# A change to a kernel

A Trainium2 kernel in raw Bass. Each change is traced through the code before it is run; then its result is given, and at the end why.

## The inputs

From the reference program:

~~~python
D_MODEL = 2048
BATCH = 1
SEQ = 1024
DEPTH = 1
MIX_WIDTH = D_MODEL
LRU_WIDTH = MIX_WIDTH // 2
LRU_BLOCKS = 8
LRU_BLOCK_DIM = LRU_WIDTH // LRU_BLOCKS
CONV_WIDTH = 4
LRU_C = 8.0
ATT_WIDTH = MIX_WIDTH - LRU_WIDTH
ATT_HEADS = 8
HEAD_DIM = ATT_WIDTH // ATT_HEADS
KV_LATENT = 256
IDX_HEADS = 16
IDX_DIM = 64
INDEX_TOPK = 256
Q_BLOCK = 128
REL_BUCKETS = 32
REL_MAX_DIST = 128
EPS = 1e-6
IN_SIZES = (
    LRU_WIDTH,
    LRU_WIDTH,
    ATT_HEADS * HEAD_DIM,
    KV_LATENT,
    ATT_WIDTH,
    IDX_HEADS * IDX_DIM,
    IDX_DIM,
    IDX_HEADS,
)
IN_COLS = sum(IN_SIZES)
IN_SPLITS = tuple(int(v) for v in np.cumsum(IN_SIZES)[:-1])
kernel_name = "hymba_rglru_dsa_hybrid"
_drawn_inputs = setup_inputs
def setup_inputs(seed: int = 0) -> dict:
    key = jax.random.key(seed)
    ks = jax.random.split(key, 20)
    f32 = jnp.float32
    nrm = lambda k, shape, scale: jax.random.normal(k, shape, f32) * scale
    a0 = jax.random.uniform(ks[9], (DEPTH, LRU_WIDTH), f32, 0.9, 0.999)
    s0 = a0 ** (1.0 / LRU_C)
    lam = jnp.log(s0) - jnp.log1p(-s0)
    return {
        "x": nrm(ks[0], (BATCH, SEQ, D_MODEL), 1.0),
        "norm_g": 1.0 + nrm(ks[1], (DEPTH, D_MODEL), 0.02),
        "w_in": nrm(ks[2], (DEPTH, D_MODEL, IN_COLS), D_MODEL ** -0.5),
        "conv_w": nrm(ks[3], (DEPTH, CONV_WIDTH, LRU_WIDTH), CONV_WIDTH ** -0.5),
        "conv_b": nrm(ks[4], (DEPTH, LRU_WIDTH), 0.01),
        "lru_wa": nrm(ks[5], (DEPTH, LRU_BLOCKS, LRU_BLOCK_DIM, LRU_BLOCK_DIM), LRU_BLOCK_DIM ** -0.5),
        "lru_ba": nrm(ks[6], (DEPTH, LRU_WIDTH), 0.01),
        "lru_wx": nrm(ks[7], (DEPTH, LRU_BLOCKS, LRU_BLOCK_DIM, LRU_BLOCK_DIM), LRU_BLOCK_DIM ** -0.5),
        "lru_bx": nrm(ks[8], (DEPTH, LRU_WIDTH), 0.01),
        "lru_lambda": lam,
        "ckv_norm_g": 1.0 + nrm(ks[10], (DEPTH, KV_LATENT), 0.02),
        "idx_k_norm_g": 1.0 + nrm(ks[11], (DEPTH, IDX_DIM), 0.02),
        "idx_k_norm_b": nrm(ks[12], (DEPTH, IDX_DIM), 0.01),
        "w_uk": nrm(ks[13], (DEPTH, ATT_HEADS, HEAD_DIM, KV_LATENT), HEAD_DIM ** -0.5),
        "w_uv": nrm(ks[14], (DEPTH, ATT_HEADS, KV_LATENT, HEAD_DIM), KV_LATENT ** -0.5),
        "w_out": nrm(ks[15], (DEPTH, MIX_WIDTH, D_MODEL), MIX_WIDTH ** -0.5),
        "rel_bias": nrm(ks[16], (REL_BUCKETS, ATT_HEADS), 0.5),
        "final_norm_g": 1.0 + nrm(ks[17], (D_MODEL,), 0.02),
    }
def setup_inputs(seed=0):
    import zlib
    import numpy as np
    out = dict(_drawn_inputs(seed))
    spreads = {}
    factors = {'norm_g': 4.841,
     'conv_b': 10.77,
     'lru_ba': 64.0,
     'lru_bx': 64.0,
     'ckv_norm_g': 8.0,
     'idx_k_norm_g': 8.0,
     'idx_k_norm_b': 8.0,
     'final_norm_g': 8.002}
    for name, (base, spread) in spreads.items():
        noise = np.random.default_rng([zlib.crc32(name.encode()), seed]).standard_normal(out[name].shape)
        drawn = base * np.exp(spread * noise) if base else spread * noise
        out[name] = __import__('jax').numpy.asarray(drawn.astype(out[name].dtype))
    for name, factor in factors.items():
        out[name] = (out[name] * factor).astype(out[name].dtype)
    return out
~~~

## The kernel

This version passes the check below. Parts that the changes do not touch are left out, as marked.

~~~python
import math
from contextlib import ExitStack
import concourse.bass as bass
from concourse import mybir
F32 = mybir.dt.float32
F32R = mybir.dt.float32r
BF16 = mybir.dt.bfloat16
ALU = mybir.AluOpType
ACT = mybir.ActivationFunctionType
AX = mybir.AxisListType
ds = bass.ds
P = 128
D = 2048
S = 1024
KT = D // P
QB = S // P
LRU = 1024
G = LRU // P
CONV = 4
NH = 8
HD = 128
C = 256
CT = C // P
IH = 16
ID = 64
TOPK = 256
BUCKETS = 32
MAX_DIST = 128
EPS = 1e-6
NT = 512
COL_XA, COL_GA, COL_Q, COL_CKV, COL_GB, COL_QI, COL_KI = 0, 1024, 2048, 3072, 3328, 4352, 5376
KW = ID + IH
PIECES = 4
PK = KT // PIECES
T_KW, T_C, T_QI, T_LRU, T_ATT = 0, 1, 3, 11, 27
TILES = 43
PARS = (CONV + 4) * G + CT + 2
XB = 4
AHEAD = 3
FIRST_SCORED = TOPK // P
UNITS = 2 * (QB - FIRST_SCORED)
SKIP = FIRST_SCORED * P
IXN = (S - SKIP) // 2
ALL_TOKENS = [(0, 0, NT), (NT, NT, NT)]
IX_TOKENS = [(0, SKIP, IXN), (NT, SKIP + IXN, IXN)]
FULL = sum((q + 1) * P for q in range(QB))
OFF = [P * q * (q + 1) // 2 for q in range(QB)]
SCORED = FULL - OFF[FIRST_SCORED]
NEG = -3.0e38
TAKEN = -3.38e38
BIG = 1.0e30
ROUNDS = TOPK // 8
BR = 3 * P
COPIES = P // NH
OC = 512
OCH = D // OC
OPK = 2
OP = KT // OPK
HALF_T = 4
CHUNKS = 2 * OCH
def off(q):
    return OFF[q] - OFF[FIRST_SCORED]
class Tally:
    def __init__(self, sem):
        self.sem, self.base, self.n = sem, 0, 0
    def did(self, ins):
        ins.then_inc(self.sem, 1)
        self.n += 1
        return self.base + self.n
    def now(self):
        return self.base + self.n
    def enter(self, i, per):
        self.start, self.per = self.base + self.n, per
        self.base, self.n = self.start + i * per, 0
    def leave(self, count):
        assert self.n == self.per, (self.n, self.per)
        self.base, self.n = self.start + count * self.per, 0
def layer(nc, a, out):
    x, w_in, w_out = a["x"][0], a["w_in"][0], a["w_out"][0]
    yl_d = nc.dram_tensor("y_lru_dram", [G, P, S], F32).ap()
    q_d = nc.dram_tensor("q_dram", [NH, P, S], F32).ap()
    gate_d = nc.dram_tensor("gate_dram", [NH, P, S], F32).ap()
    c_d = nc.dram_tensor("c_dram", [CT, P, S], F32).ap()
    wk_d = nc.dram_tensor("wuk_dram", [NH, P, CT, HD], F32).ap()
    bias_h = nc.dram_tensor("bias_rows", [NH, P * BR], F32)
    bias_d = bias_h.ap()
    ctx = ExitStack()
    with ctx:
        def sem(name):
            return ctx.enter_context(nc.semaphore(name))
        def alloc(stack):
            return lambda name, shape, dt=F32: stack.enter_context(nc.sbuf_tensor(name, shape, dt))
        sb = alloc(ctx)
        hT_hi = sb("hT_hi", [P, KT, S], F32R)
        hT_lo = sb("hT_lo", [P, KT, S], F32R)
        ident = sb("ident", [P, P])
        causal = sb("causal", [P, P])
        par_t = sb("par_t", [P, PARS])
        conv_w = par_t[:, 0:CONV * G].rearrange("p (j g) -> p j g", g=G)
        lru_p = par_t[:, CONV * G:(CONV + 4) * G].rearrange("p (k g) -> p k g", g=G)
        c_g = par_t[:, PARS - 4:PARS - 2]
        k_gb = par_t[0:ID, PARS - 2:PARS]
        decay = sb("decay", [P, 2, G])
        sp_t = sb("sp_t", [P, 5, G])
        eps = sb("eps", [P, 1])
        pause = sb("pause", [P, 1])
        stat = sb("stat", [P, 3 * XB])
        w_nat = sb("w_nat", [P, QB, IH])
        g_col = sb("g_col", [P, KT])
        sums = sb("sums", [P, QB, 3])
        sb("line_pad", [P, 8])
        ph = ExitStack()
        sbp = alloc(ph)
        w_raw = sbp("w_raw", [P, PIECES, PK, P])
        w_hi = sbp("w_hi", [P, PIECES, PK, P], F32R)
        w_lo = sbp("w_lo", [P, PIECES, PK, P], F32R)
        p0 = ExitStack()
        s0 = alloc(p0)
        xin = s0("xin", [P, XB, D])
        kw_hi = s0("kw_hi", [P, KT, KW], F32R)
        kw_lo = s0("kw_lo", [P, KT, KW], F32R)
        junk = s0("junk", [P, D], BF16)
        par_rows = s0("par_rows", [PARS, P])
        g_rows = s0("g_rows", [KT, P])
        onehot = s0("onehot", [BUCKETS, BR])
        rel = s0("rel", [BUCKETS, NH])
        rel_wide = s0("rel_wide", [BUCKETS, NH, COPIES])
        bias_sb = s0("bias_sb", [NH * COPIES, BR])
        p0.close()
        scores = sbp("scores", [P, SCORED])
        pb = ExitStack()
        sB = alloc(pb)
        ki_hi = sB("ki_hi", [P, S], F32R)
        ki_lo = sB("ki_lo", [P, S], F32R)
        pa = ExitStack()
        sA = alloc(pa)
        kw_sb = sA("kw_sb", [KW, S])
        k_t = sA("k_t", [ID, S])
        c_sb = sA("c_sb", [P, CT, S])
        c_sq = sA("c_sq", [P, CT, S])
        c_rs = sA("c_rs", [P, S])
        ones_k = sA("ones_k", [ID, ID])
        ones_c = sA("ones_c", [P, P])
        pa.close()
        stack_a1 = sB("stack_a1", [P, S], F32R)
        stack_b1 = sB("stack_b1", [P, S], F32R)
# ... lines 147 to 149 left out
        stack_a, stack_b = [stack_a0, stack_a1], [stack_b0, stack_b1]
        pb.close()
        pc = ExitStack()
        sC = alloc(pc)
        rg = sC("rg", [P, S])
        pu = ExitStack()
        xc_lo = alloc(pu)("xc_lo", [P, S], F32R)
        pu.close()
        av = sC("av", [P, S])
        ig = sC("ig", [P, S])
        pu = ExitStack()
        sU = alloc(pu)
        wuk = sU("wuk", [P, NH, C])
        wuk_t0 = sU("wuk_t0", [P, NH * CT // 2, HD])
        pu.close()
        pu = ExitStack()
        wuk_t1 = alloc(pu)("wuk_t1", [P, NH * CT // 2, HD])
        pu.close()
        wuk_t = [wuk_t0, wuk_t1]
        xc = sC("xc", [P, S])
        pu = ExitStack()
        xc_hi = alloc(pu)("xc_hi", [P, S], F32R)
        pu.close()
        th = sC("th", [P, S])
        sg = sC("sg", [P, S])
        w_gates = sC("w_gates", [P, 2, P])
        mask_at = 4 * (3 * PIECES * PK * P + SCORED + 6 * S + 2 * P)
        mask = sC("mask", [P, FULL], BF16)
        top8 = sC("top8", [P, QB, 8])
        wg_hi = sC("wg_hi", [P, 2, P], F32R)
        wg_lo = sC("wg_lo", [P, 2, P], F32R)
        pc.close()
        ph.close()
        ph = ExitStack()
        s3 = alloc(ph)
        c_t = s3("c_t", [P, CT, S])
        kT = [s3(f"kT{i}", [P, S]) for i in range(2)]
        vN = [s3(f"vN{i}", [P, QB, HD]) for i in range(2)]
        prob_sb = s3("prob_sb", [P, (8 + 7 + 6) * P])
        pT0 = s3("pT0", [P, 6, 2 * P])
        pT1 = s3("pT1", [P, 8, 2 * P])
        qT1 = s3("qT1", [P, S])
        qT0 = s3("qT0", [P, S])
        qT = [qT0, qT1]
        gate = s3("gate", [P, 2, 2 * P])
        wk = s3("wk", [P, CT, HD])
        wk_lo = s3("wk_lo", [P, CT, HD], F32R)
        wv = [s3(f"wv{i}", [P, CT, HD]) for i in range(2)]
        tb = [s3(f"tb{i}", [P, 2 * P]) for i in range(2)]
        yf = s3("yf", [P, 2 * P])
        before = 4 * (CT * S + 6 * S + 21 * P + 14 * 2 * P + 4 * P + 4 * CT * HD + 4 * P + 2 * P)
        assert before == mask_at
        s3("mask_kept", [P, FULL], BF16)
        yl_raw = s3("yl_raw", [P, NT])
        wk_hi = s3("wk_hi", [P, CT, HD], F32R)
        pT = [pT0, pT1]
        ph.close()
        ph = ExitStack()
        s4 = alloc(ph)
        wo_raw = s4("wo_raw", [P, 4, OPK, OC])
        gf_bc = s4("gf_bc", [P, D])
        wo_lo = s4("wo_lo", [P, 2, OPK, OC], F32R)
        res01 = s4("res01", [P, 2, D])
        s4("wo_pad", [P, P])
        wo_hi = s4("wo_hi", [P, 2, OPK, OC], F32R)
        res23 = s4("res23", [P, 2, D])
        res = [res01[:, 0, :], res01[:, 1, :], res23[:, 0, :], res23[:, 1, :]]
        junk4 = s4("junk4", [P, OC], BF16)
        ssq = s4("ssq", [P, HALF_T, OCH])
        fstat = s4("fstat", [P, 3, HALF_T])
        ph.close()
        latent = slice(G - CT, G)
        c_hi, c_lo = hT_hi[:, latent, :], hT_lo[:, latent, :]
        PS = [ctx.enter_context(nc.psum_tensor(f"ps{i}", [P, S], F32)) for i in range(4)]
        PJ, X = PS[0:2], PS[2:4]
        PROB_AT = [15 * P, 16 * P, 18 * P, 8 * P, 0, 15 * P, 8 * P, 0]
        prob = [prob_sb[:, PROB_AT[q]:PROB_AT[q] + (q + 1) * P] for q in range(QB)]
        LG = [PS[0][:, 0:NT], PS[0][:, NT:S], PS[1][:, 0:NT], PS[1][:, NT:S], PS[2], PS[0], PS[1], PS[2]]
        LAST = [3, 4, 4, 5, 5, 4, 3, 3]
# ... lines 229 to 235 left out
        small_cp = sem("small_cp")
        bias_in = sem("bias_in")
        bias_mm = sem("bias_mm")
        bias_cp = sem("bias_cp")
# ... lines 240 to 247 left out
        rel_made = sem("rel_made")
# ... lines 249 to 252 left out
        x_tp = sem("x_tp")
# ... lines 254 to 339 left out
        dve_step = sem("dve_step")
        pool_step = sem("pool_step")
        def scored(stack, rows):
            return stack[rows, SKIP:S].rearrange("p (n s) -> p n s", s=IXN)
        def projected(par, rows):
            return PJ[par][rows, :].rearrange("p (n s) -> p n s", s=NT)[:, :, 0:IXN]
        def out_piece(n):
            j = n // 2
            if n % 2 == 0:
                return wo_hi[:, j % 2, :, :], wo_lo[:, j % 2, :, :]
            return hT_hi[:, OPK * j:OPK * (j + 1), 0:OC], hT_lo[:, OPK * j:OPK * (j + 1), 0:OC]
        def w_rows(c0, n):
            v = w_in.rearrange("(j k p) e -> j p k e", j=PIECES, p=P)
            return [v[j, :, :, ds(c0, n)] for j in range(PIECES)]
        block = ctx.enter_context(nc.Block())
        @block.sync
        def _(sp):
            def weights(t, c0, n=P):
                for j, src in enumerate(w_rows(c0, n)):
                    sp.wait_ge(w_lo_s, 4 * t + j + 1)
                    sp.dma_start(w_raw[:, j, :, 0:n], src).then_inc(w_in_s[j], 16)
            def x_load(i):
                sp.dma_start(xin[:, i, :], x[i * P:(i + 1) * P, :]).then_inc(x_in[i], 16)
            def x_next(i):
                sp.wait_ge(x_tp, 2 * (i - XB) + 2)
                sp.dma_start(xin[:, i % XB, :], x[i * P:(i + 1) * P, :]).then_inc(x_rest[i - XB], 16)
            sp.dma_start(g_rows[:, :], a["norm_g"][0].rearrange("(k p) -> k p", p=P)).then_inc(g_in, 16)
            x_load(0)
# ... lines 368 to 394 left out
            weights(T_QI + 2, COL_QI + 2 * P)
            sp.wait_ge(c_done, 4 * CT)
            for t in range(CT):
                sp.dma_start(c_d[t], c_sb[:, t, :]).then_inc(c_st, 16)
            with sp.Fori(0, 5) as i:
                weights(T_QI + 3 + i, COL_QI + 3 * P + i * P)
            def lru_loads(g):
                weights(T_LRU + 2 * g, COL_XA + g * P)
                weights(T_LRU + 1 + 2 * g, COL_GA + g * P)
            def gate_loads(g):
                sp.wait_ge(gates_mm, g + 1)
                sp.dma_start(w_gates[:, 0, :], a["lru_wa"][0, ds(g, 1)].rearrange("o i j -> (o i) j")
                             ).then_inc(gw_in, 16)
                sp.dma_start(w_gates[:, 1, :], a["lru_wx"][0, ds(g, 1)].rearrange("o i j -> (o i) j")
                             ).then_inc(gw_in, 16)
# ... lines 410 to 417 left out
            def att_loads(h):
                weights(T_ATT + 2 * h, COL_Q + h * P)
                weights(T_ATT + 1 + 2 * h, COL_GB + h * P)
            def att_stores(h):
                sp.wait_ge(pj_free[1], h + T_ATT // 2 + 2)
                sp.dma_start(q_d[ds(h, 1)].rearrange("o p s -> (o p) s"), av[:, :]).then_inc(q_st, 16)
                sp.wait_ge(pj_free[0], h + (T_ATT + 1) // 2 + 2)
                sp.dma_start(gate_d[ds(h, 1)].rearrange("o p s -> (o p) s"), rg[:, :]).then_inc(gate_st, 16)
# ... lines 426 to 431 left out
            for k in range(2):
                sp.wait_ge(wuk_cp, k + 1)
                sp.dma_start(wk_d[k * NH // 2:(k + 1) * NH // 2].rearrange("h c t d -> c h t d"),
                             wuk_t[k][:, :, :].rearrange("c (h t) d -> c h t d", t=CT)).then_inc(wuk_st, 16)
            with sp.Fori(2, NH) as h:
                att_loads(h)
                att_stores(h - 1)
            def kv_loads(h, p, early=False):
                sp.wait_ge(wk_lo_s, h + 1)
                sp.dma_start(wk[:, :, :], wk_d[ds(h, 1)].rearrange("o p t d -> (o p) t d")).then_inc(kv_ld[p], 16)
                if not early:
                    sp.wait_ge(kv_mm_s, 4 * h - 4)
                sp.dma_start(wv[p][:, :, :], a["w_uv"][0, ds(h, 1)].rearrange("o (t p) d -> (o p) t d", p=P)
                             ).then_inc(kv_ld[p], 16)
            def qb_loads(h, p):
                sp.dma_start(qT[p][:, :], q_d[ds(h, 1)].rearrange("o p s -> (o p) s")).then_inc(qb_ld[p], 16)
                src = bias_d[ds(h, 1), P - 1:P - 1 + P * (BR - 1)].rearrange("o (p m) -> (o p) m", p=P)[:, 0:2 * P]
                sp.dma_start(tb[p][:, :], src).then_inc(qb_ld[p], 16)
            def tail_loads(h):
                for k in range(2):
                    sp.wait_ge(yl_lo, 2 * h + k + 1)
                    sp.dma_start(yl_raw[:, :], yl_d[ds(h, 1), :, k * NT:(k + 1) * NT].rearrange(
                        "o p s -> (o p) s")).then_inc(yl_ld, 16)
            def head_loads(h, p):
                kv_loads(h, p)
                sp.wait_ge(lg_used, 8 * h - 8)
                qb_loads(h, p)
                tail_loads(h - 1)
            sp.wait_ge(c_st, 16 * CT)
            sp.wait_ge(w_lo_s, 4 * TILES + 4)
            sp.dma_start(c_t[:, :, :], c_d.rearrange("t p s -> p t s")).then_inc(c_ld, 16)
# ... lines 463 to 477 left out
            v_out = w_out.rearrange("(j k p) e -> j p k e", j=OP, p=P)
            def out_weights(cg, chunk, js=range(OP)):
                for j in js:
                    sp.wait_ge(wo_lo_s, 8 * cg + j + 1)
                    sp.dma_start(wo_raw[:, j % 4, :, :], v_out[j, :, :, ds(chunk * OC, OC)]
                                 ).then_inc(wo_in[j % 4], 16)
# ... lines 484 to 491 left out
            def token_rows(th, q):
                return slice((th * HALF_T + q) * P, (th * HALF_T + q + 1) * P)
            def residual(th, q):
                sp.dma_start(res[q], x[token_rows(th, q), :]).then_inc(res_in, 16)
            def stores(th):
                for q in range(HALF_T):
                    for k in range(2):
                        sp.wait_ge(f_out, 2 * (HALF_T * th + q) + k + 1)
                        half = slice(k * D // 2, (k + 1) * D // 2)
                        sp.dma_start(out[0, token_rows(th, q), half], res[q][:, half]).then_inc(out_st[q], 16)
# ... lines 502 to 524 left out
        def _(pool):
# ... lines 526 to 535 left out
            def gain(j, n):
                return g_col[:, j * PK:(j + 1) * PK].rearrange("p (k o) -> p k o", o=1).broadcast_to([P, PK, n])
            def scale_kw(j):
                pool.wait_ge(w_in_s[j], 16)
                part = w_raw[:, j, :, 0:KW]
                nc.gpsimd.tensor_tensor(part, part, gain(j, KW), ALU.mult).then_inc(kw_g_s, 1)
            def cut_kw(j):
                part = slice(j * PK, (j + 1) * PK)
                pool.wait_ge(kw_g_s, j + 1)
                nc.gpsimd.tensor_copy(kw_hi[:, part, :], w_raw[:, j, :, 0:KW]).then_inc(w_hi_s, 1)
                pool.wait_ge(w_hi_s, j + 1)
                nc.gpsimd.tensor_tensor(kw_lo[:, part, :], w_raw[:, j, :, 0:KW], kw_hi[:, part, :].bitcast(F32),
                                        ALU.subtract).then_inc(w_lo_s, 1)
# ... lines 549 to 554 left out
            def low(t):
                for j in range(PIECES):
                    part = w_raw[:, j, :, :]
                    pool.wait_ge(w_in_s[j], 16 * t + 16)
                    nc.gpsimd.tensor_tensor(part, part, gain(j, P), ALU.mult).then_inc(w_g_s, 1)
                    pool.wait_ge(w_hi_s, 4 * t + j + 1)
                    nc.gpsimd.tensor_tensor(w_lo[:, j, :, :], part, w_hi[:, j, :, :].bitcast(F32), ALU.subtract
                                            ).then_inc(w_lo_s, 1)
# ... lines 563 to 566 left out
            def low_wk(h, p):
                pool.wait_ge(wk_hi_s, h + 1)
                nc.gpsimd.tensor_tensor(wk_lo[:, :, :], wk[:, :, :], wk_hi[:, :, :].bitcast(F32), ALU.subtract
                                        ).then_inc(wk_lo_s, 1)
# ... lines 571 to 574 left out
            def gate_loads(h):
                for r in range(4):
                    pool.wait_ge(o_used, 4 * h + r + 3)
                    pool.dma_start(gate[:, r % 2, :], gate_d[ds(h, 1), :, 2 * r * P:2 * (r + 1) * P].rearrange(
                        "o p s -> (o p) s")).then_inc(gate_ld[r % 2], 16)
# ... lines 580 to 596 left out
        def _(act):
# ... lines 598 to 608 left out
            def square(i):
                act.wait_ge(x_in[i] if i < XB else x_rest[i - XB], 16)
                step.did(nc.scalar.activation(junk[:, :], xin[:, i % XB, :], ACT.Square,
                                              accum_out=stat[:, i % XB:i % XB + 1]))
            def root_x(i):
                act.wait_ge(act_step, i + 2)
                nc.scalar.activation(stat[:, XB + i % XB:XB + i % XB + 1], stat[:, i % XB:i % XB + 1], ACT.Sqrt,
                                     scale=1.0 / D, bias=eps[:, :]).then_inc(x_sd, 1)
            def high_x(i):
                for j in range(2):
                    act.wait_ge(x_tp, 2 * i + j + 1)
                    nc.scalar.activation(
                        hT_hi[:, 8 * j:8 * j + 8, i * P:(i + 1) * P],
                        X[j][:, :].rearrange("p (t s) -> p t s", s=P), ACT.Copy).then_inc(h_hi, 1)
            def high(t, js=range(PIECES)):
                for j in js:
                    act.wait_ge(w_g_s, 4 * t + j - 3)
                    act.wait_ge(w_used, 4 * t + j + 1)
                    nc.scalar.activation(w_hi[:, j, :, :], w_raw[:, j, :, :], ACT.Copy).then_inc(w_hi_s, 1)
            act.wait_ge(eps_made, 1)
            s = step.did(nc.scalar.activation(junk[:, 0:1], eps[:, :], ACT.Sqrt))
            act.wait_ge(act_step, s)
            square(0)
            root_x(0)
            square(1)
            root_x(1)
            for i in range(QB):
                high_x(i)
                if i + 2 < QB:
                    square(i + 2)
                    root_x(i + 2)
                if XB <= i:
                    high(1, [i - XB])
            act.wait_ge(small_tp, 1)
            nc.scalar.activation(par_t[:, :], X[1][:, 0:PARS], ACT.Copy).then_inc(small_cp, 1)
            act.wait_ge(bias_mm, 1)
            nc.scalar.activation(bias_sb[:, :], X[0][:, 0:BR], ACT.Copy).then_inc(bias_cp, 1)
            act.wait_ge(kw_used, 1)
            nc.scalar.activation(kw_sb[:, :], PJ[0][0:KW, :], ACT.Copy).then_inc(pj_free[0], 1)
            high(2)
            act.wait_ge(w_used, done(1))
            nc.scalar.activation(c_sb[:, 0, :], PJ[1][:, :], ACT.Copy).then_inc(pj_free[1], 1)
            act.wait_ge(pj_free[1], 2)
            nc.scalar.activation(c_sq[:, 0, :], c_sb[:, 0, :], ACT.Square).then_inc(c_sq_s, 1)
            act.wait_ge(k_dev, 1)
            nc.scalar.activation(k_t[:, :], kw_sb[0:ID, :], ACT.Square).then_inc(k_sq, 1)
            high(3)
            act.wait_ge(w_used, done(2))
            nc.scalar.activation(c_sb[:, 1, :], PJ[0][:, :], ACT.Copy).then_inc(pj_free[0], 1)
            act.wait_ge(pj_free[0], 3)
            nc.scalar.activation(c_sq[:, 1, :], c_sb[:, 1, :], ACT.Square).then_inc(c_sq_s, 1)
            act.wait_ge(k_var, 1)
            nc.scalar.activation(k_t[:, :], X[1][0:ID, :], ACT.Sqrt, bias=eps[0:ID, :]).then_inc(k_sd, 1)
            act.wait_ge(k_nrm, 1)
            nc.scalar.activation(k_t[:, :], kw_sb[0:ID, :], ACT.Identity, scale=k_gb[:, 0:1],
                                 bias=k_gb[:, 1:2]).then_inc(k_ln, 1)
            act.wait_ge(k_ln, 1)
            nc.scalar.activation(ki_hi[0:ID, :], k_t[:, :], ACT.Copy).then_inc(k_ln, 1)
            nc.scalar.activation(ki_hi[ID:P, :], k_t[:, :], ACT.Copy).then_inc(k_ln, 1)
            high(4)
            act.wait_ge(sp_in, 1)
            nc.scalar.activation(sp_t[:, 1, :], sp_t[:, 0, :], ACT.Exp).then_inc(sp_exp, 1)
            act.wait_ge(c_var, 1)
            act.wait_ge(bias_st, 16)
            nc.scalar.activation(c_rs[:, :], X[1][:, :], ACT.Sqrt, bias=eps[:, :]).then_inc(c_sd, 1)
            act.wait_ge(ki_done, 2)
            act.wait_ge(w_tp, 1)
            def stacks(t, par):
                act.wait_ge(w_used, done(t))
                act.wait_ge(ix_mm, t * UNITS - UNITS * (T_QI - 1))
                a, b = slice(0, ID), slice(ID, P)
                nc.scalar.activation(scored(stack_a[par], a), projected(par, a), ACT.Copy).then_inc(st_hi, 1)
                nc.scalar.activation(scored(stack_b[par], b), projected(par, b), ACT.Copy).then_inc(st_hi, 1)
            def relus(t, ms):
                for m in ms:
                    q = FIRST_SCORED + m % (UNITS // 2)
                    w = (q + 1) * P
                    k = t * UNITS + (m - UNITS * T_QI)
                    act.wait_ge(ix_mm, k + 1 + 2 * UNITS)
                    act.wait_ge(ix_acc, k + 7)
                    nc.scalar.activation(relu[m % 2][:, 0:w], X[m % 2][:, 0:w], ACT.Relu).then_inc(ix_relu, 1)
            def act_b(t, par):
                stacks(t - 1, 1 - par)
                for j in range(PIECES):
                    high(t + 1, [j])
                    relus(t - 1, range(min(4 * j, UNITS), min(4 * j + 4, UNITS)))
            act_b(T_QI + 1, 0)
            act.wait_ge(c_st, 16 * CT)
            with act.Fori(0, 3) as i:
                act_b(i * 2 + (T_QI + 2), 1)
# ... lines 699 to 702 left out
            def lru(g, first=False):
# ... lines 704 to 710 left out
                act.wait_ge(gw_in, g * 32 + 32)
                nc.scalar.activation(wg_hi[:, :, :], w_gates[:, :, :], ACT.Copy).then_inc(wg_hi_s, 1)
                act.wait_ge(pj_free[1], g + T_LRU // 2 + 2)
                nc.scalar.activation(xc_hi[:, :], xc[:, :], ACT.Copy).then_inc(xc_hi_s, 1)
                high(g * 2 + (T_LRU + 2))
                act.wait_ge(gates_mm, g + 2)
# ... lines 717 to 733 left out
            def high_wk(p, turn):
                act.wait_ge(kv_ld[p], turn * 32 + 32)
                nc.scalar.activation(wk_hi[:, :, :], wk[:, :, :], ACT.Copy).then_inc(wk_hi_s, 1)
            def att(h, last):
                high(h * 2 + (T_ATT + 1))
                act.wait_ge(w_used, h * 8 + done(T_ATT))
                act.wait_ge(q_st, h * 16 + 16)
                nc.scalar.activation(av[:, :], PJ[1][:, :], ACT.Copy, scale=-HD ** -0.5).then_inc(pj_free[1], 1)
                if not last:
                    high(h * 2 + (T_ATT + 2))
                else:
                    act.wait_ge(c_ld, 16)
                    act.wait_ge(w_used, 4 * (TILES - 1) + G // PK + 4)
                    nc.scalar.activation(c_hi, c_t[:, :, :], ACT.Copy).then_inc(c_hi_s, 1)
                    high_wk(0, 0)
                act.wait_ge(w_used, h * 8 + done(T_ATT + 1))
# ... lines 750 to 761 left out
            def kv(h, p, part, ks=range(2)):
                for k in ks:
                    act.wait_ge(kv_mm_s, 4 * h + 2 * part + k + 1)
                    src = X[1][:, k * NT:(k + 1) * NT]
                    if part == 0:
                        dst = kT[p][:, k * NT:(k + 1) * NT]
                    else:
                        dst, src = vN[p][:, 4 * k:4 * k + 4, :], src.rearrange("p (t d) -> p t d", d=HD)
                    nc.scalar.activation(dst, src, ACT.Copy).then_inc(kv_cp, 1)
            def softexp(h, q):
                act.wait_ge(lg_used, 8 * h + q + 1)
                nc.scalar.activation(prob[q], prob[q], ACT.Exp, scale=-1.0,
                                     bias=sums[:, q, 0:1], accum_out=sums[:, q, 1:2]).then_inc(p_exp, 1)
            def p_copy(h, q):
                act.wait_ge(p_tp, 8 * h + q + 4)
                if q % 2 == 0:
                    act.wait_ge(ro_mm, 4 * h + q // 2 + 3)
                nc.scalar.activation(pT[(q // 2) % 2][:, 0:q + 1, (q % 2) * P:(q % 2) * P + P],
                                     LG[q][:, 0:(q + 1) * P].rearrange("p (t s) -> p t s", s=P),
                                     ACT.Copy).then_inc(p_cp, 1)
            def act_head(h, p, turn=None, last=False):
                for q in range(QB):
# ... lines 784 to 815 left out
            act_head(7, 1, last=True)
            def out_high(cg, js):
                for j in js:
                    act.wait_ge(wo_in[j % 4], 32 * cg + 16 * (j // 4) + 16)
                    act.wait_ge(wo_used, 8 * cg + j + 1)
                    nc.scalar.activation(wo_hi[:, j % 2, :, :], wo_raw[:, j % 4, :, :], ACT.Copy
                                         ).then_inc(wo_hi_s, 1)
            def squares(cg, c, half=None):
                for q in range(HALF_T):
                    act.wait_ge(o_add, 4 * cg + q + 9)
                    act.wait_ge(o_sq, 4 * cg + q + 1)
                    nc.scalar.activation(junk4[:, :], res[q][:, ds(c * OC, OC)], ACT.Square,
                                         accum_out=ssq[:, q, ds(c, 1)]).then_inc(o_sq, 1)
                    if half == 1:
                        root_mean(q, 1)
                if half == 0:
                    root_mean(0, HALF_T)
            def root_mean(q, n):
                act.wait_ge(f_tot, 1 if n > 1 else q + 2)
                nc.scalar.activation(fstat[:, 1, q:q + n], fstat[:, 0, q:q + n], ACT.Sqrt, scale=1.0 / D,
                                     bias=eps[:, :]).then_inc(f_sd, 1)
            out_high(0, range(2))
            def last_high(ns):
                for n in ns:
                    act.wait_ge(wo_in[n % 4], 32 * (CHUNKS - 2) + 16 * (n // 4) + 16)
                    if n % 2 == 0:
                        act.wait_ge(wo_used, OP * (CHUNKS - 2) + n // 2 + 1)
                    nc.scalar.activation(out_piece(n)[0], wo_raw[:, n % 4, :, :], ACT.Copy).then_inc(wo_hi_s, 1)
            with act.Fori(0, OCH - 1) as c:
                out_high(c, range(2, OP))
# ... lines 846 to 861 left out
        def _(pe):
# ... lines 863 to 869 left out
            pe.wait_ge(g_in, 16)
            nc.tensor.transpose(X[0][:, 0:KT], g_rows[:, :], ident[0:KT, 0:KT]).then_inc(g_tp, 1)
            pe.wait_ge(g_made, 1)
            def triple(o, j, k, tok):
                kt = j * PK + k
                hi, lo = hT_hi[:, kt, tok], hT_lo[:, kt, tok]
                whi, wlo = w_hi[:, j, k, :], w_lo[:, j, k, :]
                nc.tensor.matmul(o, wlo, hi, start=(kt == 0), stop=False)
                nc.tensor.matmul(o, whi, lo, start=False, stop=False)
                return nc.tensor.matmul(o, whi, hi, start=False, stop=(kt == KT - 1))
            def turn_x(i):
                pe.wait_ge(x_norm, i + 1)
                for j in range(2):
                    if i > 0:
                        pe.wait_ge(h_lo, 2 * i - 1 + j)
                    for n in range(8):
                        last = nc.tensor.transpose(X[j][:, n * P:(n + 1) * P],
                                                   xin[:, i % XB, (8 * j + n) * P:(8 * j + n + 1) * P], ident[:, :])
                    last.then_inc(x_tp, 1)
            def keys_tokens(at, n):
                for kt in range(KT):
                    if kt % PK == 0:
                        pe.wait_ge(w_lo_s, PIECES + kt // PK + 1)
                    o, tok = PJ[0][0:KW, at:at + n], slice(at, at + n)
                    nc.tensor.matmul(o, kw_lo[:, kt, :], hT_hi[:, kt, tok], start=(kt == 0), stop=False)
                    nc.tensor.matmul(o, kw_hi[:, kt, :], hT_lo[:, kt, tok], start=False, stop=False)
                    last = nc.tensor.matmul(o, kw_hi[:, kt, :], hT_hi[:, kt, tok], start=False, stop=(kt == KT - 1))
                return last
            def project_tile(t, par, turn, between=None, parts=ALL_TOKENS, js=range(PIECES), last_part=True):
                pe.wait_ge(pj_free[par], turn + 1)
                for j in js:
                    pe.wait_ge(w_lo_s, 4 * t + j + 1 + PIECES)
                    for k in range(PK):
                        kt = j * PK + k
                        for at, tok, n in parts:
                            last = triple(PJ[par][:, at:at + n], j, k, slice(tok, tok + n))
                        if k == PK - 1 and last_part:
                            last.then_inc(w_used, 1)
                        if between:
                            between(kt)
            turn_x(0)
            for i in range(QB):
                if i + 1 < QB:
                    turn_x(i + 1)
                if i < XB:
                    pe.wait_ge(h_lo, 2 * i + 2)
                    keys_tokens(i * P, P)
                else:
                    project_tile(T_C, 1, 0, parts=ALL_TOKENS[:1], js=[i - XB], last_part=False)
            pe.wait_ge(h_lo, 2 * QB)
            keys_tokens(NT, NT).then_inc(kw_used, 1)
            pe.wait_ge(small_in, 16 * 8)
            nc.tensor.transpose(X[1][:, 0:PARS], par_rows[:, :], ident[0:PARS, 0:PARS]).then_inc(small_tp, 1)
            pe.wait_ge(rel_made, 1)
            nc.tensor.matmul(X[0][:, 0:BR], rel_wide[:, :, :].rearrange("b h c -> b (h c)"), onehot[:, :],
                             start=True, stop=True).then_inc(bias_mm, 1)
            project_tile(T_C, 1, 0, parts=ALL_TOKENS[1:])
            pe.wait_ge(small_cp, 1)
            pe.wait_ge(pj_free[0], 2)
            pe.wait_ge(bias_cp, 1)
            pe.wait_ge(ones_made, 1)
            for n in range(2):
                last = nc.tensor.matmul(X[0][0:ID, n * NT:(n + 1) * NT], ones_k[:, :],
                                        kw_sb[0:ID, n * NT:(n + 1) * NT], start=True, stop=True)
            last.then_inc(k_mean, 1)
            project_tile(2, 0, 1)
            pe.wait_ge(k_sq, 1)
            for n in range(2):
# ... lines 938 to 940 left out
            for q in range(QB):
                last = nc.tensor.transpose(X[0][:, q * IH:(q + 1) * IH], kw_sb[ID:KW, q * P:(q + 1) * P],
                                           ident[ID:KW, ID:KW])
            last.then_inc(w_tp, 1)
# ... lines 945 to 952 left out
            def score(t, par, turn, ms, first=False):
                for m in ms:
# ... lines 955 to 971 left out
                    last.then_inc(ix_mm, 1)
            def step_b(t, par, turn, first=False, parts=IX_TOKENS):
                before = turn - 1 + par
                project_tile(t, par, turn, between=lambda kt: score(
                    t - 1, 1 - par, before, range(kt - 3, kt - 2) if 3 <= kt < UNITS + 3 else [], first), parts=parts)
# ... lines 977 to 1009 left out
            def keys(o, k):
                for t in range(CT):
                    hi, lo = (hT[:, G - CT + t, k * NT:(k + 1) * NT] for hT in (hT_hi, hT_lo))
                    nc.tensor.matmul(o, wk_lo[:, t, :], hi, start=(t == 0), stop=False)
                    nc.tensor.matmul(o, wk_hi[:, t, :], lo, start=False, stop=False)
                    last = nc.tensor.matmul(o, wk_hi[:, t, :], hi, start=False, stop=(t == CT - 1))
                return last
# ... lines 1017 to 1036 left out
            def logits(h, q, p, turn):
                w = (q + 1) * P
                if q == 0:
                    pe.wait_ge(qb_ld[p], turn * 32 + 32)
                    pe.wait_ge(kv_cp, 4 * h + 2)
                pe.wait_ge(p_cp, 8 * h + q + 5 - LAST[q])
                for n in range(0, w, NT):
                    e = min(n + NT, w)
                    last = nc.tensor.matmul(LG[q][:, n:e], qT[p][:, q * P:(q + 1) * P], kT[p][:, n:e],
                                            start=True, stop=True)
                last.then_inc(lg_mm, 1)
            def turn_p(h, q):
                pe.wait_ge(p_norm, 8 * h + q + 1)
                for t in range(q + 1):
                    last = nc.tensor.transpose(LG[q][:, t * P:(t + 1) * P], prob[q][:, t * P:(t + 1) * P],
                                               ident[:, :])
                last.then_inc(p_tp, 1)
# ... lines 1054 to 1104 left out
            def banks(u, q):
                return PS[2 * u + q // 2][:, (q % 2) * NT:(q % 2) * NT + OC]
# ... lines 1107 to 1144 left out
        def _(dve):
# ... lines 1146 to 1153 left out
            def chain(ins):
                dve.wait_ge(dve_step, step.did(ins))
            def hold():
                nc.vector.memset(pause[:, :], 0.0)
            nc.vector.memset(eps[:, :], EPS).then_inc(eps_made, 1)
            nc.vector.memset(par_rows[:, :], 0.0).then_inc(rows_clear, 1)
            dve.wait_ge(g_tp, 1)
            nc.vector.tensor_copy(g_col[:, :], X[0][:, 0:KT]).then_inc(g_made, 1)
            def norm_x(i):
                dve.wait_ge(x_sd, i + 1)
                root, inverse = (stat[:, k * XB + i % XB:k * XB + i % XB + 1] for k in (1, 2))
                chain(nc.vector.reciprocal(inverse, root))
                nc.vector.tensor_scalar(xin[:, i % XB, :], xin[:, i % XB, :], inverse, None, ALU.mult
                                        ).then_inc(x_norm, 1)
            def low_x(i):
                for j in range(2):
                    dve.wait_ge(h_hi, 2 * i + j + 1)
                    part = (slice(None), slice(8 * j, 8 * j + 8), slice(i * P, (i + 1) * P))
                    tt(hT_lo[part], X[j][:, :].rearrange("p (t s) -> p t s", s=P),
                       hT_hi[part].bitcast(F32), ALU.subtract).then_inc(h_lo, 1)
            norm_x(0)
            for i in range(QB):
                if i + 1 < QB:
                    norm_x(i + 1)
                low_x(i)
            dve.wait_ge(bias_in, 32)
            nc.vector.tensor_copy(rel_wide[:, :, :], rel[:, :].rearrange("b (h o) -> b h o", o=1).broadcast_to(
                [BUCKETS, NH, COPIES])).then_inc(rel_made, 1)
            dve.wait_ge(x_tp, 2 * QB)
            chain(nc.vector.memset(ones_k[:, :], 1.0 / ID))
            nc.vector.memset(ones_c[:, :], 1.0 / C).then_inc(ones_made, 1)
            chain(nc.vector.memset(scores[:, :], 0.0))
            dve.wait_ge(consts, 1)
            for q in range(FIRST_SCORED, QB):
                s = step.did(nc.vector.tensor_copy(scores[:, off(q) + q * P:off(q) + (q + 1) * P], causal[:, :]))
            dve.wait_ge(dve_step, s)
            dve.wait_ge(small_cp, 1)
            lam = lru_p[:, 3, :]
            chain(nc.vector.tensor_scalar(sp_t[:, 4, :], lam, -1.0, None, ALU.mult))
            chain(nc.vector.tensor_scalar(sp_t[:, 2, :], sp_t[:, 4, :], 0.0, None, ALU.max))
            tt(sp_t[:, 0, :], sp_t[:, 4, :], lam, ALU.min).then_inc(sp_in, 1)
            dve.wait_ge(k_mean, 1)
            tt(kw_sb[0:ID, :], kw_sb[0:ID, :], X[0][0:ID, :], ALU.subtract).then_inc(k_dev, 1)
            dve.wait_ge(k_sd, 1)
            chain(nc.vector.reciprocal(k_t[:, :], k_t[:, :]))
            tt(kw_sb[0:ID, :], kw_sb[0:ID, :], k_t[:, :], ALU.mult).then_inc(k_nrm, 1)
            dve.wait_ge(w_tp, 1)
            nc.vector.tensor_scalar(w_nat[:, :, :], X[0][:, 0:QB * IH].rearrange("p (q h) -> p q h", h=IH),
                                    IH ** -0.5 * ID ** -0.5, None, ALU.mult).then_inc(w_nat_s, 1)
            dve.wait_ge(k_ln, 3)
            tt(ki_lo[0:ID, :], k_t[:, :], ki_hi[0:ID, :].bitcast(F32), ALU.subtract).then_inc(ki_done, 1)
            tt(ki_lo[ID:P, :], k_t[:, :], ki_hi[0:ID, :].bitcast(F32), ALU.subtract).then_inc(ki_done, 1)
            dve.wait_ge(sp_exp, 1)
            z, s_, q_, p_ = (sp_t[:, k, :] for k in (1, 3, 4, 0))
            chain(nc.vector.tensor_scalar(s_, z, 2.0, None, ALU.add))
            chain(nc.vector.reciprocal(s_, s_))
# ... lines 1210 to 1216 left out
            chain(nc.vector.tensor_scalar(decay[:, 0, :], p_, 8.0, None, ALU.mult))
            nc.vector.tensor_scalar(decay[:, 1, :], p_, -8.0, None, ALU.mult).then_inc(dec_s, 1)
            def stacks(t, par):
                dve.wait_ge(st_hi, t * 2 - 2 * (T_QI - 1))
                a, b = slice(0, ID), slice(ID, P)
                tt(scored(stack_a[par], b), projected(par, a), scored(stack_a[par], a).bitcast(F32), ALU.subtract)
                tt(scored(stack_b[par], a), projected(par, b), scored(stack_b[par], b).bitcast(F32), ALU.subtract
                   ).then_inc(pj_free[par], 1)
            def norm_latent(j):
                tok = slice(j * S // 4, (j + 1) * S // 4)
                if j == 0:
                    dve.wait_ge(c_sd, 1)
                chain(nc.vector.reciprocal(c_rs[:, tok], c_rs[:, tok]))
                for t in range(CT):
                    stt(c_sb[:, t, tok], c_sb[:, t, tok], c_g[:, t:t + 1], c_rs[:, tok], ALU.mult, ALU.mult
                        ).then_inc(c_done, 1)
# ... lines 1233 to 1245 left out
            def dve_b(t, par, first=False):
                stacks(t - 1, 1 - par)
                add_scores(t - 1, first)
# ... lines 1249 to 1255 left out
            def top_rounds(n):
                for _ in range(n):
                    for q in range(FIRST_SCORED, QB):
                        found = step.did(nc.vector.max(top8[:, q, :], scores[:, off(q):off(q) + (q + 1) * P]))
                    dve.wait_ge(dve_step, found)
                    hold()
                    for q in range(FIRST_SCORED, QB):
                        left = scores[:, off(q):off(q) + (q + 1) * P]
                        marked = step.did(nc.vector.match_replace(left, top8[:, q, :], left, TAKEN))
                    dve.wait_ge(dve_step, marked)
                    hold()
# ... lines 1267 to 1296 left out
            def finish_gate(h):
                dve.wait_ge(d_sig, h + 1)
                dve.wait_ge(gate_st, h * 16 + 16)
                tt(rg[:, :], PJ[0][:, :], ig[:, :], ALU.mult).then_inc(pj_free[0], 1)
# ... lines 1301 to 1328 left out
            def normalise(h, q):
                dve.wait_ge(p_exp, 8 * h + q + 1)
                chain(nc.vector.reciprocal(sums[:, q, 2:3], sums[:, q, 1:2]))
                nc.vector.tensor_scalar(prob[q], prob[q], sums[:, q, 2:3], None, ALU.mult).then_inc(p_norm, 1)
            def gated(h, r):
                dve.wait_ge(ro_mm, 4 * h + r + 5)
                dve.wait_ge(gate_ld[r % 2], h * 32 + 16 * (r // 2) + 16)
                dve.wait_ge(y_att, 4 * h + r + 1)
                tt(yf[:, :], X[1][:, (r % 2) * NT:(r % 2) * NT + 2 * P], gate[:, r % 2, :], ALU.mult).then_inc(o_used, 1)
            def cut_y(h, r):
                tok = slice(2 * r * P, 2 * (r + 1) * P)
                dve.wait_ge(o_used, 4 * h + r + 5)
                y3 = yf[:, :].rearrange("p (o s) -> p o s", o=1)
                chain(nc.vector.tensor_copy(hT_hi[:, ds(h + G, 1), tok], y3))
                tt(hT_lo[:, ds(h + G, 1), tok], y3, hT_hi[:, ds(h + G, 1), tok].bitcast(F32), ALU.subtract
                   ).then_inc(y_att, 1)
            def low_y(h, k):
                dve.wait_ge(yl_hi, 2 * h + k + 1)
                piece = (slice(None), ds(h, 1), slice(k * NT, (k + 1) * NT))
                tt(hT_lo[piece], yl_raw[:, :].rearrange("p (o s) -> p o s", o=1),
                   hT_hi[piece].bitcast(F32), ALU.subtract).then_inc(yl_lo, 1)
# ... lines 1350 to 1386 left out
            def add_residual(cg, c, u, half=None):
                for q in range(HALF_T):
                    if q < HALF_T - 1 or half == 1:
                        dve.wait_ge(o_mm, cg * (HALF_T - 1) + q + 1)
                    else:
                        dve.wait_ge(wo_used, cg * OP + OP + 2)
                    r = res[q][:, ds(c * OC, OC)]
                    tt(r, PS[2 * u + q // 2][:, (q % 2) * NT:(q % 2) * NT + OC], r, ALU.add).then_inc(o_add, 1)
                    if half == 1:
                        final_norm(cg, q, 1)
                if half == 0:
                    final_norm(cg, 0, HALF_T)
            def final_norm(cg, q, n):
                dve.wait_ge(o_sq, 4 * cg + q + n + 1)
                nc.vector.reduce_sum(fstat[:, 0, q:q + n], ssq[:, q:q + n, :], AX.X).then_inc(f_tot, 1)
                dve.wait_ge(f_sd, 1 if n > 1 else q + 2)
                chain(nc.vector.reciprocal(fstat[:, 2, q:q + n], fstat[:, 1, q:q + n]))
                for k in range(q, q + n):
                    for part in (slice(0, D // 2), slice(D // 2, D)):
                        stt(res[k][:, part], res[k][:, part], fstat[:, 2, k:k + 1], gf_bc[:, part],
                            ALU.mult, ALU.mult).then_inc(f_out, 1)
# ... lines 1408 to 1415 left out
def distance_buckets():
    import numpy as np
    dist = np.maximum(2 * P - 1 - np.arange(BR), 0)
    exact = BUCKETS // 2
    far = exact + (np.log(np.maximum(dist, 1) / exact) / math.log(MAX_DIST / exact)
                   * (BUCKETS - exact)).astype(np.int64)
    bucket = np.where(dist < exact, dist, np.minimum(far, BUCKETS - 1))
    hot = (np.arange(BUCKETS)[:, None] == bucket[None, :]).astype(np.float32)
    hot[BUCKETS - 1] -= 1.0
    return np.ascontiguousarray(-hot)
_INS = ["x", "norm_g", "w_in", "conv_w", "conv_b", "lru_wa", "lru_ba", "lru_wx", "lru_bx", "lru_lambda",
        "ckv_norm_g", "idx_k_norm_g", "idx_k_norm_b", "w_uk", "w_uv", "w_out", "rel_bias", "final_norm_g"]
def kernel(**inputs):
# ... lines 1429 to 1435 left out
    for name, v in values.items():
        arrays[f"in_{name}"] = v
        aps[name] = nc.dram_tensor(f"in_{name}", v.shape, mybir.dt.from_np(v.dtype), kind="ExternalInput").ap()
    out = nc.dram_tensor("out_0", (1, S, D), F32, kind="ExternalOutput").ap()
# ... lines 1440 to 1443 left out
~~~

## The check

Each version is built for the chip and then run in the instruction-level simulator with its race detector on. The run must end, and the outputs must be finite and agree with the reference within bounds. A version can fail by a data race, a semaphore race, a deadlock, NaN or inf, wrong values, a read of memory that it has not written, or a refusal by the build. The simulator fills memory that was never written with NaN and refuses most reads of bytes that still belong to an earlier tile. The race detector takes semaphore waits and drains, with what follows from them, as order. Queue order serves between TensorE's matmuls and transposes, except in the row-tile case below; on another engine it does not order a compute instruction's write after an earlier compute instruction's read, whatever the distance. It also counts as data races, when nothing orders them, two engines on one PSUM bank and 32-partition quadrant, reads included; two matmuls from different row tiles of one tiling mode into one bank and quadrant; and two Pool instructions in which different Q7 cores both read or both write the same 16 partitions, the cores being counted from each operand's start partition. A wait on an engine's compute instruction covers its earlier compute instructions. Most reads of SBUF or PSUM bytes last written under another tensor's name are refused, padding included.

## Change 1, to the kernel above

~~~diff
--- before.py
+++ after.py
@@ -91,24 +91,28 @@
         def alloc(stack):
             return lambda name, shape, dt=F32: stack.enter_context(nc.sbuf_tensor(name, shape, dt))
         sb = alloc(ctx)
+        eps = sb("eps", [P, 1])
+        pause = sb("pause", [P, 1])
+        stat = sb("stat", [P, 16])
+        sums = sb("sums", [P, QB, 3])
+        g_col = sb("g_col", [P, KT])
+        sb("line_pad", [P, 24])
         hT_hi = sb("hT_hi", [P, KT, S], F32R)
         hT_lo = sb("hT_lo", [P, KT, S], F32R)
         ident = sb("ident", [P, P])
         causal = sb("causal", [P, P])
-        par_t = sb("par_t", [P, PARS])
+        pw = ExitStack()
+        sW = alloc(pw)
+        w_nat = sW("w_nat", [P, QB, IH])
+        par_t = sW("par_t", [P, PARS + 4])
         conv_w = par_t[:, 0:CONV * G].rearrange("p (j g) -> p j g", g=G)
         lru_p = par_t[:, CONV * G:(CONV + 4) * G].rearrange("p (k g) -> p k g", g=G)
         c_g = par_t[:, PARS - 4:PARS - 2]
         k_gb = par_t[0:ID, PARS - 2:PARS]
-        decay = sb("decay", [P, 2, G])
-        sp_t = sb("sp_t", [P, 5, G])
-        eps = sb("eps", [P, 1])
-        pause = sb("pause", [P, 1])
-        stat = sb("stat", [P, 3 * XB])
-        w_nat = sb("w_nat", [P, QB, IH])
-        g_col = sb("g_col", [P, KT])
-        sums = sb("sums", [P, QB, 3])
-        sb("line_pad", [P, 8])
+        decay = sW("decay", [P, 2, G])
+        sp_t = sW("sp_t", [P, 5, G])
+        pw.close()
+        wk_hi = sb("wk_hi", [P, CT, HD], F32R)
         ph = ExitStack()
         sbp = alloc(ph)
         w_raw = sbp("w_raw", [P, PIECES, PK, P])
@@ -117,15 +121,15 @@
         p0 = ExitStack()
         s0 = alloc(p0)
         xin = s0("xin", [P, XB, D])
-        kw_hi = s0("kw_hi", [P, KT, KW], F32R)
-        kw_lo = s0("kw_lo", [P, KT, KW], F32R)
+        kw_hi = s0("kw_hi", [P, KT, 96], F32R)[:, :, 0:KW]
+        kw_lo = s0("kw_lo", [P, KT, 96], F32R)[:, :, 0:KW]
         junk = s0("junk", [P, D], BF16)
         par_rows = s0("par_rows", [PARS, P])
         g_rows = s0("g_rows", [KT, P])
         onehot = s0("onehot", [BUCKETS, BR])
+        bias_sb = s0("bias_sb", [NH * COPIES, BR])
+        rel_wide = s0("rel_wide", [BUCKETS, NH, COPIES])
         rel = s0("rel", [BUCKETS, NH])
-        rel_wide = s0("rel_wide", [BUCKETS, NH, COPIES])
-        bias_sb = s0("bias_sb", [NH * COPIES, BR])
         p0.close()
         scores = sbp("scores", [P, SCORED])
         pb = ExitStack()
@@ -175,9 +179,9 @@
         w_gates = sC("w_gates", [P, 2, P])
         mask_at = 4 * (3 * PIECES * PK * P + SCORED + 6 * S + 2 * P)
         mask = sC("mask", [P, FULL], BF16)
-        top8 = sC("top8", [P, QB, 8])
         wg_hi = sC("wg_hi", [P, 2, P], F32R)
         wg_lo = sC("wg_lo", [P, 2, P], F32R)
+        top8 = sC("top8", [P, QB, 8])
         pc.close()
         ph.close()
         ph = ExitStack()
@@ -201,7 +205,6 @@
         assert before == mask_at
         s3("mask_kept", [P, FULL], BF16)
         yl_raw = s3("yl_raw", [P, NT])
-        wk_hi = s3("wk_hi", [P, CT, HD], F32R)
         pT = [pT0, pT1]
         ph.close()
         ph = ExitStack()
@@ -640,7 +643,7 @@
                 if XB <= i:
                     high(1, [i - XB])
             act.wait_ge(small_tp, 1)
-            nc.scalar.activation(par_t[:, :], X[1][:, 0:PARS], ACT.Copy).then_inc(small_cp, 1)
+            nc.scalar.activation(par_t[:, 0:PARS], X[1][:, 0:PARS], ACT.Copy).then_inc(small_cp, 1)
             act.wait_ge(bias_mm, 1)
             nc.scalar.activation(bias_sb[:, :], X[0][:, 0:BR], ACT.Copy).then_inc(bias_cp, 1)
             act.wait_ge(kw_used, 1)
@@ -911,11 +914,11 @@
             for i in range(QB):
                 if i + 1 < QB:
                     turn_x(i + 1)
-                if i < XB:
+                if i in (1, 3):
                     pe.wait_ge(h_lo, 2 * i + 2)
-                    keys_tokens(i * P, P)
-                else:
-                    project_tile(T_C, 1, 0, parts=ALL_TOKENS[:1], js=[i - XB], last_part=False)
+                    keys_tokens((i - 1) * P, 2 * P)
+                elif i > 3:
+                    project_tile(T_C, 1, 0, parts=ALL_TOKENS[:1], js=[i - 4], last_part=False)
             pe.wait_ge(h_lo, 2 * QB)
             keys_tokens(NT, NT).then_inc(kw_used, 1)
             pe.wait_ge(small_in, 16 * 8)
@@ -1180,6 +1183,7 @@
             nc.vector.tensor_copy(rel_wide[:, :, :], rel[:, :].rearrange("b (h o) -> b h o", o=1).broadcast_to(
                 [BUCKETS, NH, COPIES])).then_inc(rel_made, 1)
             dve.wait_ge(x_tp, 2 * QB)
+            dve.wait_ge(rel_made, 1)
             chain(nc.vector.memset(ones_k[:, :], 1.0 / ID))
             nc.vector.memset(ones_c[:, :], 1.0 / C).then_inc(ones_made, 1)
             chain(nc.vector.memset(scores[:, :], 0.0))
~~~

### Trace

1. Hunks in the diff's order.
   - Top-level SBUF: `eps`, `pause`, `stat` (12 to 16 columns), `sums`, `g_col` and `line_pad` move to the front. `w_nat`, `par_t` (68 to 72 columns), `decay` and `sp_t` go into a closed stack `pw`. `wk_hi` is allocated over them.
   - `p0`: `kw_hi` and `kw_lo` get rows of 96, sliced to 80. `bias_sb`, `rel_wide` and `rel` are reordered.
   - `sC`: `top8` goes after `wg_lo`. `s3`: `wk_hi` is removed.
   - ACT writes `par_t[:, 0:PARS]`.
   - PE: `keys_tokens` runs at i = 1 and 3 with 256 tokens, not at i = 0..3 with 128.
   - DVE: a new `dve.wait_ge(rel_made, 1)` before the memset of `ones_k`.

2. Space, in bytes per partition. With each tensor rounded up to 32 bytes, the new front part is 32+32+64+96+64+96 = 384. `hT` adds 131072 and `ident` with `causal` 1024. `pw` is 512+288+64+160 = 1024, and `wk_hi` is 2*128*4 = 1024, an exact overlay. The total is 133504, against 133440 before (133448 against 133352 without rounding).
   The phase maxima, counted from `w_raw`, are as follows. `pa` ends at 24576+54528 = 79104. `sC` ends at 67072+9216+2304 = 78592. `s3` ends at 78336, where it was 79360. `p0` ends at 24576+53792 = 78368.
   The peak is therefore 212608, where the old one was 212800; the Trainium skill's SBUF page puts the usable space near 208 KiB, 212992. It fits. The assertion `before == mask_at` counts nothing that moved: 16768 words on both sides.

3. Does `par_t` with 72 columns leave unwritten bytes that are read? PARS = 64+2+2 = 68. `conv_w`, `lru_p`, `c_g` and `k_gb` lie in columns 0 to 67, and the copy fills exactly 0:68. Columns 68 to 71 have no printed reader. `stat` uses columns up to 2*4+3 = 11. Closed.

4. Are the new key views legal? `s0("kw_hi", ...)[:, :, 0:KW]` is an access pattern, and the code already slices patterns further, as in `res[q][:, half]`. `kw_hi[:, part, :]` has step 96 and run 80; `bitcast(F32)` keeps 4 bytes. `kw_lo[:, kt, :]` is 80 contiguous columns. Pool writes each 80-wide run that PE reads, so the 16 pad columns are never read.

5. The `p0` overlay, with offsets after `w_lo`. New: `xin` 0–32768, `kw_hi` –38912, `kw_lo` –45056, `junk` –49152, `par_rows` –49664, `g_rows` –50176, `onehot` –51712, `bias_sb` –53248, `rel_wide` –53760, `rel` –53792.
   Above them: `scores` 0–16896, `ki_hi` and `ki_lo` –25088, `kw_sb` –29184, `k_t` –33280, `c_sb` –41472, `c_sq` –49664, `c_rs` –53760, `ones_k` –54016, `ones_c` –54528.

6. Is each later writer ordered behind the old readers?
   - `k_t`, `c_sb` and `c_sq` over `kw_hi` and `kw_lo`: ACT passed `act.wait_ge(kw_used, 1)`, set by the last key matmul. PE's earlier reads and, through `w_lo_s`, Pool's cuts are covered.
   - `c_sq` over `junk`: only ACT writes `junk`. Before `c_sq[:, 0, :]` ACT waits `pj_free[1]` at 2, reached by its own `c_sb` copy, which covers the earlier squares.
   - `c_sq[:, 1, :]` is 45568–49664 and covers `par_rows`: ACT passed `small_tp`, set by the transpose that reads it.
   - `c_rs` covers `g_rows`, `onehot`, `bias_sb` and `rel_wide`. ACT passed `bias_mm`, after PE's reads of all but `bias_sb`, and `act.wait_ge(bias_st, 16)` stands directly before the first write. The number 16 suits one DMA whose issuing line is left out.

7. `rel` at 53760 now lies under `ones_k`. DVE reads it in the copy to `rel_wide`, then memsets `ones_k`. Would the write follow the read with nothing between? The added `dve.wait_ge(rel_made, 1)` waits for that copy, whose `then_inc(rel_made, 1)` precedes it in DVE's stream. The DMA that fills `rel` was waited for by `bias_in` at 32. PE's wait on the same count is not disturbed, and no cycle arises. All 64x64 of `ones_k` is written before PE reads it after `ones_made`.

8. `wk_hi` over `w_nat`, `par_t`, `decay` and `sp_t`: can a reader still be open at the first write? The first printed write is `high_wk(0, 0)` inside the last `att`, after `act.wait_ge(w_used, 4 * (TILES - 1) + G // PK + 4)`, that is 168+2+4 = 174.
   PE adds four per tile. `done` is not printed, but `high(1)` asks for 5 to 8 before tile 1 raises `w_used`, which implies a start of 8. So 174 means piece 1 of tile 42.

9. What does 174 carry? `project_tile(42, 0, ...)` first waits `pj_free[0]`, which DVE raises in `finish_gate`, here for an earlier head, after all LRU groups in DVE's stream. It also waits `w_lo_s` from Pool for tile 42, and Pool's `low` waited on ACT's `w_hi_s` for that tile. So DVE's, Pool's and ACT's own earlier reads are covered.
   The index phase (`w_nat`) and LRU phase (`decay`, `par_t`) precede tile 42; the weight order T_QI, T_LRU, T_ATT shows it. The bodies of `add_scores` and `lru` are left out. No printed line names the four tensors after that. Later PE and Pool reads of `wk_hi` follow a full write of all 1024 bytes.

10. `top8`: before, offsets after `mask` were `top8` 0–256, `wg_hi` –1280, `wg_lo` –2304, with `yl_raw` over 0–2048 and `wk_hi` from 2048. Now `wg_hi` and `wg_lo` fill 0–2048 under `yl_raw`, and `top8` lies clear at 2048–2304. Does `yl_raw` meet anything new? Only the last 256 bytes of `wg_lo`. These are read by the same gate matmuls as the rest, and SP's `sp.wait_ge(w_lo_s, 4 * TILES + 4)` before the `c_t` load stands after all projection weights were cut. The first `yl_raw` load sits in `tail_loads`; its first call may be in lines left out.
   Closed as far as printed lines go.

11. PE keys. i=0: `turn_x(1)` only. i=1: `turn_x(2)`, wait `h_lo` 4, keys for tokens 0–255. i=2: `turn_x(3)`. i=3: `turn_x(4)`, wait `h_lo` 8, tokens 256–511. i=4: `turn_x(5)`, tile 1 with js=[0]. i=7: js=[3].
    `h_lo` 4 means `low_x(0)` and `low_x(1)`, which covers both blocks; `h_hi` precedes each. `turn_x(4)` already needs `h_lo` 7 and 8, so the second wait adds no cycle. `keys_tokens` raises nothing at these calls, and Pool's cuts and ACT's `high_x` wait on no key matmul.

12. Accumulation: both groups lie in bank 0 of PJ[0], 80 partitions. The second group's `start` clears the written-bits of the bank, not its data, as the Trainium skill's PSUM page says. The first group is complete by then (kt 15 issued), so columns 0–255 stand. N = 256 is within 512. ACT reads PJ[0] only after `kw_used`.

13. Weighing: no fault found. The riskiest new access is the ACT write of `wk_hi` over the parameter tensors, closed by the `w_used` wait at 174 through `pj_free[0]`. The next is `ones_k` over `rel`, closed by the new `rel_made` wait. Remaining doubt sits in the left-out bodies of `lru` and `add_scores`. The forecast is a pass.

Verdict before the run: it passes the check (chance of passing: 88 in 100).

### Result

The version passed the check. It also gave the right result on a Trainium2 chip.

## Why change 1 passed

A near version failed with a data race:

~~~text
RaceCondition: Single-core race (core 0)
WRITE(bias_sb) without proper synchronization with prior op WRITE(ones_k) which is DVE instruction #37, but this WRITE is only synchronized with DVE instructions through #36.
Prior Instruction I-6739 : DVE Memset wait:S[x_tp]>=16 out=[dt.float32@ones_k_set:[[64, 64], [1, 64]]] mode=Const constant=1015021568  update:S[dve_step]++1
Current Instruction I-1128 : ACT Activation wait:S[bias_mm]>=1 out=[dt.float32@bias_sb_set:[[384, 128], [1, 384]]] in=[dt.float32@ps2_set:[[1024, 128], [1, 384]], 0, 1, 0] func=ActivationFunctionType.Copy  update:S[bias_cp]++1
Prior Instruction Traceback:
  File
~~~

From that version to this one:

~~~diff
--- before.py
+++ after.py
@@ -128,7 +128,7 @@
         g_rows = s0("g_rows", [KT, P])
         onehot = s0("onehot", [BUCKETS, BR])
+        bias_sb = s0("bias_sb", [NH * COPIES, BR])
+        rel_wide = s0("rel_wide", [BUCKETS, NH, COPIES])
         rel = s0("rel", [BUCKETS, NH])
-        rel_wide = s0("rel_wide", [BUCKETS, NH, COPIES])
-        bias_sb = s0("bias_sb", [NH * COPIES, BR])
         p0.close()
         scores = sbp("scores", [P, SCORED])
@@ -1184,4 +1184,5 @@
                 [BUCKETS, NH, COPIES])).then_inc(rel_made, 1)
             dve.wait_ge(x_tp, 2 * QB)
+            dve.wait_ge(rel_made, 1)
             chain(nc.vector.memset(ones_k[:, :], 1.0 / ID))
             nc.vector.memset(ones_c[:, :], 1.0 / C).then_inc(ones_made, 1)
~~~

The edit most easily broken is the wider row of `kw_hi` and `kw_lo`: 96 instead of 80 columns pushes the following `p0` tensors up by 2048 bytes. In the kernel before the change `bias_sb` ended at 51744, wholly under `c_rs` (49664–53760), whose first write stands behind `act.wait_ge(bias_st, 16)`.

In the near version the order `rel`, `rel_wide`, `bias_sb` puts `bias_sb` at 52256–53792. Its last 32 bytes lie under `ones_k` (53760–54016). DVE's memset of `ones_k` waits for `x_tp` at 16 and ACT's copy into `bias_sb` for `bias_mm`; neither orders the two. The message names exactly that pair: I-6739 and I-1128.

Here `bias_sb` takes 51712–53248, back under `c_rs`, and `rel` alone, 53760–53792, lies under `ones_k`. DVE itself reads `rel` for `rel_wide`, so `dve.wait_ge(rel_made, 1)` puts the memset after that read. The rule, from the check's text, is that queue order outside TensorE does not order a compute instruction's write after an earlier compute instruction's read. The near run shows what the reordering prevents. The version without the added wait was not run.

The trace in hindsight. The forecast was right. Steps 5 to 7 decided it: the recounted offsets put `bias_sb` at 51712–53248 under `c_rs` and `rel` at 53760 under `ones_k`, closed by `bias_st` and `rel_made`. The peak of 212608 bytes, the 174 of `w_used` and the `h_lo` counts 4 and 8 recount correctly.

Step 13 ranks `wk_hi` over the parameter tensors above `ones_k` over `rel`; the near version failed beside the second place. Step 6 rested on the left-out DMA behind `bias_st`, and steps 9 and 10 on unprinted parts of `lru`, `add_scores` and early loads. The pass settles those doubts for the simulator; the chip run gave the right result.

To carry over. When a padded tensor shifts its neighbours in an overlaid SBUF region, recompute every offset and check, for each tensor now underneath, that the wait before the new writer covers the old one's last access. On VectorE this includes its own earlier reads.
